# A change to a kernel

A Trainium2 kernel in Tile. Each change is traced through the code before it is run; then its result is given, and at the end why.

## The inputs

From the reference program:

~~~python
D_MODEL = 1024
BATCH = 1
SEQ = 1024
DEPTH = 2
N_META = 16
BLOCK = 128
PAD = BLOCK - N_META
MLA_HEADS = 8
MLA_NOPE = 64
MLA_ROPE = 32
MLA_QK = MLA_NOPE + MLA_ROPE
MLA_V = 64
Q_LORA = 384
KV_LORA = 256
ROPE_BASE = 10000.0
FOX_HEADS = 8
FOX_DIM = 64
CONV_WIDTH = 3
D_FF = 4 * D_MODEL
EPS = 1e-6
NEG = -1e30
N_EVEN = (DEPTH + 1) // 2
N_ODD = DEPTH // 2
ATTN_SPLITS = (Q_LORA, KV_LORA, MLA_ROPE, FOX_HEADS * FOX_DIM, FOX_HEADS * FOX_DIM, FOX_HEADS * FOX_DIM, FOX_HEADS)
ATTN_IN = Q_LORA + KV_LORA + MLA_ROPE + 3 * FOX_HEADS * FOX_DIM + FOX_HEADS
MIX_OUT = MLA_HEADS * MLA_V + FOX_HEADS * FOX_DIM
kernel_name = "hybrid_mla_fox_shortconv_trunk"
_drawn_inputs = setup_inputs
def setup_inputs(seed: int = 0) -> dict:
    key = jax.random.key(seed)
    ks = iter(jax.random.split(key, 32))
    def nrm(shape, scale):
        return jax.random.normal(next(ks), shape, jnp.float32) * scale
    def gain(shape):
        return 1.0 + 0.02 * jax.random.normal(next(ks), shape, jnp.float32)
    out_scale = (2.0 * DEPTH) ** -0.5
    return {
        "x": nrm((BATCH, SEQ, D_MODEL), 1.0),
        "meta_tokens": nrm((N_META, D_MODEL), 1.0),
        "g_mix": gain((DEPTH, D_MODEL)),
        "g_mlp": gain((DEPTH, D_MODEL)),
        "w_in_attn": nrm((N_EVEN, D_MODEL, ATTN_IN), D_MODEL ** -0.5),
        "g_cq": gain((N_EVEN, Q_LORA)),
        "w_uq": nrm((N_EVEN, Q_LORA, MLA_HEADS * MLA_QK), Q_LORA ** -0.5),
        "g_ckv": gain((N_EVEN, KV_LORA)),
        "w_ukv": nrm((N_EVEN, KV_LORA, MLA_HEADS * (MLA_NOPE + MLA_V)), KV_LORA ** -0.5),
        "g_q_mla": gain((N_EVEN, MLA_QK)),
        "g_k_mla": gain((N_EVEN, MLA_QK)),
        "g_q_fox": gain((N_EVEN, FOX_DIM)),
        "g_k_fox": gain((N_EVEN, FOX_DIM)),
        "b_forget": 2.0 + nrm((N_EVEN, FOX_HEADS), 0.1),
        "w_out_attn": nrm((N_EVEN, MIX_OUT, D_MODEL), MIX_OUT ** -0.5 * out_scale),
        "w_in_conv": nrm((N_ODD, D_MODEL, 3 * D_MODEL), D_MODEL ** -0.5),
        "conv_w": nrm((N_ODD, CONV_WIDTH, D_MODEL), CONV_WIDTH ** -0.5),
        "w_out_conv": nrm((N_ODD, D_MODEL, D_MODEL), D_MODEL ** -0.5 * out_scale),
        "w_mlp_up": nrm((DEPTH, D_MODEL, D_FF), D_MODEL ** -0.5),
        "w_mlp_down": nrm((DEPTH, D_FF, D_MODEL), D_FF ** -0.5 * out_scale),
    }
def setup_inputs(seed=0):
    import zlib
    import numpy as np
    out = dict(_drawn_inputs(seed))
    spreads = {}
    factors = {'g_mix': 3.743,
     'g_mlp': 3.4,
     'g_cq': 8.0,
     'g_ckv': 8.0,
     'g_q_mla': 8.0,
     'g_k_mla': 8.0,
     'g_q_fox': 8.0,
     'g_k_fox': 8.0,
     'b_forget': 64.0}
    for name, (base, spread) in spreads.items():
        noise = np.random.default_rng([zlib.crc32(name.encode()), seed]).standard_normal(out[name].shape)
        drawn = base * np.exp(spread * noise) if base else spread * noise
        out[name] = __import__('jax').numpy.asarray(drawn.astype(out[name].dtype))
    for name, factor in factors.items():
        out[name] = (out[name] * factor).astype(out[name].dtype)
    return out
~~~

## The kernel

This version passes the check below. Parts that the changes do not touch are left out, as marked.

~~~python
from contextlib import ExitStack
import numpy as np
import concourse.bass as bass
import concourse.tile as tile
from concourse import mybir
from concourse.masks import make_identity
from concourse._compat import with_exitstack
F32 = mybir.dt.float32
BF16 = mybir.dt.bfloat16
F32R = mybir.dt.float32r
AF = mybir.ActivationFunctionType
ALU = mybir.AluOpType
AX = mybir.AxisListType
PSUM = bass.MemoryType.PSUM
DRAM = bass.MemoryType.DRAM
P = 128
D = 1024
KD = 8
NM = 16
NT = 1040
C0 = 14
NC = NT - C0
NTT = 9
EPS = 1e-6
NEG = -1e30
BIG = 3.0e38
NQL, NKL = 384, 256
DFF = 4096
LAG = 3
NS = 6
NPT = 10
TT = [(P * i, P) for i in range(8)] + [(1024, 16)]
def _split(n, most):
    parts = -(-n // most)
    w = -(-n // parts)
    w += w % 2
    return [(a, min(n, a + w)) for a in range(0, n, w)]
@with_exitstack
def trunk(ctx: ExitStack, tc: tile.TileContext, a: dict, out: bass.AP):
    nc = tc.nc
    V, S, G, T = nc.vector, nc.scalar, nc.gpsimd, nc.tensor
    def mm(ps, l, r, first, last):
        T.matmul(ps, lhsT=l, rhs=r, start=first, stop=last)
    def f(t):
        return t.bitcast(F32)
    def f32r(t):
        return t.bitcast(F32R)
    const = ctx.enter_context(tc.tile_pool(name="const", bufs=1))
    small = ctx.enter_context(tc.tile_pool(name="small", bufs=3))
    S.preload_act_table_set("natural_log_exp_and_others")
    ident = const.tile([P, P], F32, name="ident")
    make_identity(nc, ident)
    ones = const.tile([P, P], F32, name="ones")
    G.memset(ones, 1.0)
    gain = const.tile([P, 4, KD], F32, name="gain")
    nc.sync.dma_start(out=gain, in_=a["gain"])
    def rsqrt(out, var, n, scale, shape, tag, pool=small, w=None):
        e = V
        v = pool.tile(shape, F32, name="rs" + tag + "v")[:n]
        v = v if w is None else v[:, :w]
        e.tensor_scalar(out=v, in0=var, scalar1=scale, scalar2=EPS, op0=ALU.mult, op1=ALU.add)
        y = pool.tile(shape, F32, name="rs" + tag + "y")[:n]
        y = y if w is None else y[:, :w]
        S.activation(out=y, in_=v, func=AF.Ln)
        S.activation(out=y, in_=y, func=AF.Exp, scale=-0.5)
        t = pool.tile(shape, F32, name="rs" + tag + "t")[:n]
        t = t if w is None else t[:, :w]
        e.tensor_tensor(out=t, in0=y, in1=y, op=ALU.mult)
        e.tensor_tensor(out=t, in0=t, in1=v, op=ALU.mult)
        e.tensor_scalar(out=t, in0=t, scalar1=-0.5, scalar2=1.5, op0=ALU.mult, op1=ALU.add)
        e.tensor_tensor(out=out, in0=y, in1=t, op=ALU.mult)
    outs = ExitStack()
    with ExitStack() as att:
        ac = att.enter_context(tc.tile_pool(name="ac", bufs=1, side="right"))
        cs = ac.tile([P, NTT, 32], F32, name="cs")
        nc.scalar.dma_start(out=cs, in_=a["cossin"])
        grope = ac.tile([P, 2, 32], F32, name="grope")
        nc.scalar.dma_start(out=grope, in_=a["g_rope"].partition_broadcast(P))
        bfor = ac.tile([P, 8], F32, name="bfor")
        nc.scalar.dma_start(out=bfor, in_=a["b_forget"].partition_broadcast(P))
        gfox = ac.tile([P, 2, 64], F32, name="gfox")
        nc.scalar.dma_start(out=gfox, in_=a["g_fox"].partition_broadcast(P))
        gmla = ac.tile([P, 2], F32, name="gmla")
        V.memset(gmla, 1.0)
        nc.scalar.dma_start(out=gmla[0:64, :], in_=a["g_nope"])
        gc = ac.tile([P, 5], F32, name="gc")
        nc.scalar.dma_start(out=gc, in_=a["g_c"])
        V.tensor_scalar(out=gfox[:, 0], in0=gfox[:, 0], scalar1=0.125, scalar2=None, op0=ALU.mult)
        tab = []
        for w in range(2):
            tb = ac.tile([P, NTT, 4, 16], F32, name=f"tab{w}")
            g1 = grope[:, w, 0:16].unsqueeze(1).broadcast_to([P, NTT, 16])
            g2 = grope[:, w, 16:32].unsqueeze(1).broadcast_to([P, NTT, 16])
            for n, (x0, g) in enumerate(((0, g1), (0, g2), (16, g2), (16, g1))):
                V.tensor_tensor(out=tb[:, :, n, :], in0=cs[:, :, x0:x0 + 16], in1=g, op=ALU.mult)
            tab.append(tb)
        zmask = ac.tile([P, NT], BF16, name="zmask")
        G.memset(zmask, 0.0)
        G.affine_select(out=zmask[:, 912:], in_=zmask[:, 912:], compare_op=ALU.is_ge, fill=NEG, base=0,
                        pattern=[[-1, P]], channel_multiplier=1)
        identb = ac.tile([P, P], BF16, name="identb")
        V.tensor_copy(out=identb, in_=ident)
        maskb = zmask[:, 912:]
        tri = ac.tile([P, P], F32, name="tri")
        G.memset(tri, 1.0)
        G.affine_select(out=tri, in_=tri, compare_op=ALU.is_ge, fill=0.0, base=0, pattern=[[1, P]], channel_multiplier=-1)
        r = ac.tile([P, NTT], F32, name="r")
        kpe = ac.tile([P, NTT, 32], F32, name="kpe")
        sspe = ac.tile([P, NTT], F32, name="sspe")
        lat = ac.tile([P, 2, NTT], F32, name="lat")
        G.memset(lat, 1.0)
        lf = ac.tile([P, NTT, 8], F32, name="lf")
        G.memset(lf, 0.0)
        G.memset(kpe, 0.0)
        F0 = ac.tile([16, 8], F32, name="F0")
        Fq = ac.tile([P, 8, 8], F32, name="Fq")
        dr = ctx.enter_context(tc.tile_pool(name="dr", bufs=1, space=DRAM))
        frow_d = dr.tile([8, NT], F32, name="frow_d")
        c_d = dr.tile([NT, NQL + NKL], F32, name="c_d")
        mix_d = [dr.tile([P, NC], F32, name=f"mix_d{p}") for p in range(8)]
        fop_d = [dr.tile([8, P, NT], F32, name=f"fop_d{w}") for w in range(2)]
        qk_d = [dr.tile([8, P, NTT, 96], F32, name=f"qk_d{w}") for w in range(2)]
        v_d = [dr.tile([4, P, NTT, P], F32, name=f"v_d{w}") for w in range(2)]
        h_d = [dr.tile([P, NC], F32, name=f"h_d{m}") for m in range(KD)]
        op = att.enter_context(tc.tile_pool(name="op", bufs=8, side="right", reuse_waits="tile"))
        psum = att.enter_context(tc.tile_pool(name="psA", bufs=1, space=PSUM))
        banks = {"sc": 3, "tr": 3, "pq": 1, "av": 1}
        def bank(tag):
            return psum.tile([P, 512], F32, name=tag, bufs=banks[tag])
        with ExitStack() as s1:
            hg = s1.enter_context(tc.tile_pool(name="hg", bufs=1, side="right"))
            wst = s1.enter_context(tc.tile_pool(name="wst", bufs=4, side="right"))
            wsp = s1.enter_context(tc.tile_pool(name="wsp", bufs=11, side="right"))
            jk = s1.enter_context(tc.tile_pool(name="jk", bufs=2, side="right"))
            def weight(name, N, k):
                raw = wst.tile([P, 512], F32, name="wraw")[:, :N]
                nc.sync.dma_start(out=raw, in_=a[name][:, k, :])
                h = wsp.tile([P, 512], F32R, name="wH")[:, :N]
                l = wsp.tile([P, 512], F32R, name="wL")[:, :N]
                V.tensor_copy(out=h, in_=raw)
                G.tensor_tensor(out=l, in0=raw, in1=f(h), op=ALU.subtract)
                return h, l
            def weights(name, N):
                w = [weight(name, N, k) for k in range(KD)]
                return [x[0] for x in w], [x[1] for x in w]
            xs = ExitStack()
            xp = xs.enter_context(tc.tile_pool(name="xp", bufs=1))
            acc = [xp.tile([P, 9 * P], F32, name=f"acc{n}") for n in range(2)]
# ... lines 149 to 152 left out
            for k in range(KD):
                xk = xp.tile([P, NT], F32, name="xk", bufs=3)
                nc.sync.dma_start(out=xk, in_=a["xT"][k])
                W0.append(weight("w_g0", 296, k))
                h = hg.tile([P, NT], F32R, name=f"hgH{k}")
                l = hg.tile([P, NT], F32R, name=f"hgL{k}")
# ... lines 159 to 161 left out
                sq = xp.tile([P, NT], F32, name="xsq", bufs=2)
                S.activation(out=sq, in_=xk, func=AF.Square)
                (G, V)[k % 2].tensor_tensor(out=acc[k % 2][:, :NT], in0=acc[k % 2][:, :NT], in1=sq, op=ALU.add)
                H.append(h)
                L.append(l)
# ... lines 167 to 169 left out
            pss = bank("av")
            V.tensor_tensor(out=acc[0], in0=acc[0], in1=acc[1], op=ALU.add)
            for i in range(NTT):
                mm(pss[:, i:i + 1], acc[0][:, P * i:P * i + P], ones[:, 0:1], True, True)
            rsqrt(r, pss[:, 0:NTT], P, 1.0 / D, [P, NTT], "r")
            xs.close()
            r2 = small.tile([P, NTT], F32, name="r2", bufs=1)
            V.tensor_tensor(out=r2, in0=r, in1=r, op=ALU.mult)
            def project(i, WH, WL, N):
                t0, m = TT[i]
                ps = bank("sc")[:m, :N]
                n = 0
                for k in range(KD):
                    for x, w in ((H, WH), (H, WL), (L, WH)):
                        mm(ps, x[k][:, t0:t0 + m], w[k], n == 0, n == 23)
                        n += 1
                return ps
            def latent(ps, i, m, n, c0, which):
                j = jk.tile([P, 512], F32, name="jk")[:m, :n]
                S.activation(out=j, in_=ps, func=AF.Square, accum_out=lat[:m, which, i:i + 1])
                j = jk.tile([P, 512], F32, name="cr")[:m, :n]
                V.tensor_copy(out=j, in_=ps)
                nc.sync.dma_start(out=c_d[TT[i][0]:TT[i][0] + m, c0:c0 + n], in_=j)
            W = [x[0] for x in W0], [x[1] for x in W0]
            for i, (t0, m) in enumerate(TT):
                ps = part[i] if i < 7 else project(i, *W, 296)
                latent(ps[:, 0:NKL], i, m, NKL, NQL, 1)
                V.tensor_scalar(out=kpe[:m, i, :], in0=ps[:, 256:288], scalar1=r[:m, i:i + 1], scalar2=None, op0=ALU.mult)
                V.scalar_tensor_tensor(out=lf[:m, i, :], in0=ps[:, 288:296], scalar=r[:m, i:i + 1], in1=bfor[:m],
                                       op0=ALU.mult, op1=ALU.add)
            fx = ExitStack()
            fp = fx.enter_context(tc.tile_pool(name="fp", bufs=1, reuse_waits="tile"))
            sh = [P, NTT, 8]
            az = fp.tile(sh, F32, name="az", bufs=1)
            V.tensor_scalar(out=az, in0=lf, scalar1=-1.0, scalar2=None, op0=ALU.mult)
            V.tensor_tensor(out=az, in0=az, in1=lf, op=ALU.max)
            V.tensor_scalar(out=lf, in0=lf, scalar1=0.0, scalar2=None, op0=ALU.min)
            S.activation(out=az, in_=az, func=AF.Exp, scale=-1.0)
            den = fp.tile(sh, F32, name="den", bufs=1)
            V.tensor_scalar(out=den, in0=az, scalar1=2.0, scalar2=None, op0=ALU.add)
            V.reciprocal(out=den, in_=den)
            V.tensor_tensor(out=az, in0=az, in1=den, op=ALU.mult)
            s2 = fp.tile(sh, F32, name="s2", bufs=1)
            V.tensor_tensor(out=s2, in0=az, in1=az, op=ALU.mult)
            V.tensor_scalar(out=den, in0=s2, scalar1=1.0 / 17, scalar2=1.0 / 15, op0=ALU.mult, op1=ALU.add)
            for c in (13, 11, 9, 7, 5, 3, 1):
                V.tensor_tensor(out=den, in0=den, in1=s2, op=ALU.mult)
                V.tensor_scalar(out=den, in0=den, scalar1=1.0 / c, scalar2=None, op0=ALU.add)
            V.tensor_tensor(out=den, in0=den, in1=az, op=ALU.mult)
            V.scalar_tensor_tensor(out=lf, in0=den, scalar=-2.0, in1=lf, op0=ALU.mult, op1=ALU.add)
            j = fp.tile([P, NTT, 32], F32, name="pesq", bufs=1)
            V.tensor_tensor(out=j, in0=kpe, in1=kpe, op=ALU.mult)
            V.tensor_reduce(out=sspe, in_=j, axis=AX.X, op=ALU.add)
            kro = fp.tile([P, NTT, 32], F32, name="kro", bufs=1)
            V.tensor_tensor(out=kro, in0=kpe, in1=tab[1][:, :, 0:2, :].rearrange("p t a b -> p t (a b)"), op=ALU.mult)
            for w in range(2):
                V.tensor_tensor(out=j[:, :, 16 * w:16 * w + 16], in0=kpe[:, :, 16 - 16 * w:32 - 16 * w],
                                in1=tab[1][:, :, 2 + w, :], op=ALU.mult)
            V.tensor_tensor(out=kpe[:, :, 0:16], in0=kro[:, :, 0:16], in1=j[:, :, 0:16], op=ALU.subtract)
            V.tensor_tensor(out=kpe[:, :, 16:32], in0=kro[:, :, 16:32], in1=j[:, :, 16:32], op=ALU.add)
            W = weights("w_g1", NQL)
            for i, (t0, m) in enumerate(TT):
                ps = project(i, *W, NQL)
                latent(ps, i, m, NQL, 0, 0)
            for w, n in ((0, NQL), (1, NKL)):
                V.tensor_tensor(out=lat[:, w], in0=lat[:, w], in1=r2, op=ALU.mult)
                rsqrt(lat[:, w], lat[:, w], P, 1.0 / n, [P, NTT], "r")
                V.tensor_tensor(out=lat[:, w], in0=lat[:, w], in1=r, op=ALU.mult)
            frow = fp.tile([8, NT], F32, name="frow", bufs=1)
            pre = fp.tile([P, NTT, 8], F32, name="pre", bufs=1)
            G.memset(pre[:, 0, :], 0.0)
            for i in range(1, NTT):
                G.tensor_tensor(out=pre[:, i, :], in0=pre[:, i - 1, :], in1=lf[:, i - 1, :], op=ALU.add)
            pq = bank("av")
            for i0, i1 in ((0, 4), (4, 8), (8, 9)):
                ps = bank("tr")
                n = 0
                for i in range(i0, i1):
                    m = TT[i][1]
                    mm(ps[0:8, n:n + m], lf[:, i, :], tri[:, :m], True, False)
                    mm(ps[0:8, n:n + m], pre[:, i, :], ones[:, :m], False, True)
                    n += m
# ... lines 252 to 260 left out
            fs = s1.enter_context(tc.tile_pool(name="fs", bufs=2, reuse_waits="tile"))
            late = []
            def turn(w, t0, m, hl):
                ts = fs.tile([P, 8, P], F32, name="ts")
                for h0 in (0, 4):
                    pt = bank("tr")
                    for h in range(4):
                        T.transpose(pt[:, P * h:P * h + m], f(hl)[:, h0 + h, :], ident[:m, :m])
                    o = f32r(ts)[:, h0:h0 + 4, :m]
                    x = pt.rearrange("p (h t) -> p h t", t=P)[:, :, :m]
                    if h0:
                        V.tensor_copy(out=o, in_=x)
# ... lines 273 to 275 left out
            for w in range(2):
                W = weights(f"w_g{2 + w}", 512)
                for i, (t0, m) in enumerate(TT):
                    ps = project(i, *W, 512)
                    j = jk.tile([P, 512], F32, name="jk")[:m]
                    S.activation(out=j, in_=ps, func=AF.Square)
                    ss = small.tile([P, 8], F32, name="fss")[:m]
                    V.tensor_reduce(out=ss, in_=j.rearrange("p (h d) -> p h d", d=64), axis=AX.X, op=ALU.add)
                    V.tensor_scalar(out=ss, in0=ss, scalar1=r2[:m, i:i + 1], scalar2=None, op0=ALU.mult)
                    rr = small.tile([P, 8], F32, name="frr")[:m]
                    rsqrt(rr, ss, m, 1.0 / 64, [P, 8], "f")
                    V.tensor_scalar(out=rr, in0=rr, scalar1=r[:m, i:i + 1], scalar2=None, op0=ALU.mult)
                    x = jk.tile([P, 512], F32, name="cr")[:m].rearrange("p (h d) -> p h d", d=64)
                    V.tensor_tensor(out=x, in0=ps.rearrange("p (h d) -> p h d", d=64),
                                    in1=rr.unsqueeze(2).broadcast_to([m, 8, 64]), op=ALU.mult)
                    G.tensor_tensor(out=x, in0=x, in1=gfox[:m, w].unsqueeze(1).broadcast_to([m, 8, 64]), op=ALU.mult)
                    hl = fs.tile([P, 8, P], F32R, name="hl", bufs=3)[:m]
                    S.copy(out=hl[:, :, 0:64], in_=x)
                    G.tensor_tensor(out=hl[:, :, 64:128], in0=x, in1=f(hl)[:, :, 0:64], op=ALU.subtract)
                    late.append((w, t0, m, hl))
                    if len(late) > 2:
                        turn(*late.pop(0))
            W = weights("w_g4", 512)
            for i, (t0, m) in enumerate(TT):
                ps = project(i, *W, 512)
                if late:
                    turn(*late.pop(0))
                x = jk.tile([P, 512], F32, name="cr")[:m]
                S.activation(out=x, in_=ps, func=AF.Copy, scale=r[:m, i:i + 1])
                nc.scalar.dma_start(out=v_d[0].rearrange("r p i d -> p r i d")[:m, :, i], in_=x.rearrange("p (r d) -> p r d", d=P))
        tm = att.enter_context(tc.tile_pool(name="tm", bufs=2, side="right", reuse_waits="tile"))
        awork = att.enter_context(tc.tile_pool(name="awork", bufs=1, side="right", reuse_waits="tile"))
        Sb = [awork.tile([P, 9 * P], F32, name=f"Sb{n}") for n in range(NS)]
        for t in Sb:
            G.memset(t, 0.0)
        scount = [0]
        S0 = awork.tile([16, 16, 16], F32, name="S0")
        bias0 = awork.tile([16, 8, 16], F32, name="bias0")
        MS = 96.0 ** -0.5
        hq, vt = {}, {}
        def operand():
            return op.tile([P, NT], F32, name="op")
        def tokens(t, src):
            nc.sync.dma_start(out=t[:, 0:8], in_=src[:, 0:8])
            nc.sync.dma_start(out=t[0:16, 8], in_=src[0:16, 8])
        def values_load(h):
            if h % 2 == 0:
                vt[h // 2] = tm.tile([P, NTT, P], F32, name="v")
                tokens(vt[h // 2], v_d[1 - h // 8][h % 8 // 2])
        def first_scores(h, bias0, scale):
            ps = bank("sc")
            pp = hq[h][0]
            for x, (Q, K) in enumerate(pp):
                mm(ps[:, :256], Q[:, 0:P], K[:, 0:256], x == 0, x == len(pp) - 1)
            V.scalar_tensor_tensor(out=S0[:, h, :], in0=ps[0:16, 0:16], scalar=scale, in1=bias0, op0=ALU.mult, op1=ALU.add)
        def fox_prep(h):
            values_load(h)
# ... lines 333 to 342 left out
            b = bias0[:, w, :]
            V.tensor_tensor(out=b, in0=nf[0:16, 0:16], in1=zmask[0:16, 912:928], op=ALU.add)
            V.tensor_scalar(out=b, in0=b, scalar1=F0[:, w:w + 1], scalar2=None, op0=ALU.add)
            first_scores(h, b, 1.0)
        def mla_prep(h):
# ... lines 348 to 350 left out
            for w in range(2):
                x.append(tm.tile([P, NTT, 96], F32, name=f"tm{w}"))
# ... lines 353 to 365 left out
                                           op0=ALU.mult, op1=ALU.subtract)
                    yield
                ops += [h_[:96], l_[:96]]
            qH, qL, kH, kL = ops
            hq[h] = [(qH, kH), (qH, kL), (qL, kH)], None
            first_scores(h, zmask[0:16, 912:928], MS)
        def softmax(h, j):
            pp, nf = hq[h]
            fox = nf is not None
            nk = NM + P * j
            q0 = NM + P * (j - 1)
            sb = Sb[scount[0] % NS]
            scount[0] += 1
            mx = small.tile([P, 4], F32, name="mx", bufs=6)
            n = 0
            for c0, c1 in _split(nk, 512):
                ps = bank("sc")
                w = max(c1 - c0, 256)
                dg = fox and c1 > q0
                for x, (Q, K) in enumerate(pp):
                    mm(ps[:, :w], Q[:, q0:q0 + P], K[:, c0:c0 + w], x == 0, x == len(pp) - 1 and not dg)
                if dg:
                    d = max(c0, q0)
                    mm(ps[:, d - c0:c1 - c0], identb, maskb[:, d - q0:c1 - q0], False, True)
                b = nf[:, c0:c1] if fox else zmask[:, 912 - q0 + c0:912 - q0 + c1]
                V.tensor_tensor_reduce(
                    out=sb[:, c0:c1], in0=ps[:, :c1 - c0], in1=b, scale=-1.0 if fox else -MS,
                    scalar=BIG if n == 0 else mx[:, n - 1:n], op0=ALU.add, op1=ALU.min, accum_out=mx[:, n:n + 1])
                n += 1
            nm = mx[:, n - 1:n]
            if fox:
                t = Fq[:, j - 1, h - 8:h - 7]
                nm = small.tile([P, 1], F32, name="nm", bufs=6)
                V.tensor_scalar(out=nm, in0=mx[:, n - 1:n], scalar1=t, scalar2=t, op0=ALU.subtract, op1=ALU.add)
            ls = small.tile([P, 1], F32, name="ls", bufs=6)
            S.activation(out=sb[:, :nk], in_=sb[:, :nk], func=AF.Exp, bias=nm, scale=-1.0, accum_out=ls)
            V.reciprocal(out=ls, in_=ls)
            G.tensor_scalar(out=sb[:, :nk], in0=sb[:, :nk], scalar1=ls, scalar2=1.0, op0=ALU.mult, op1=ALU.mult)
            return sb
        pts = {}
        def transposes(h, j, sb):
            base = 0 if j < 5 else 4
            halves = ((base + 1, base + 4), (base + 2, base + 3))
            x = 0 if j in halves[0] else 1
            if j == base + 1:
                pts[h] = [[awork.tile([P, 3, 256], F32, name="pt", bufs=NPT) for _ in range(-(-(hv[1] + 1) // 3))]
                          for hv in halves]
            pt, jj = pts[h][x], halves[x].index(j)
            for b0 in range(0, j + 1, 3):
                b1 = min(j + 1, b0 + 3)
                ps = bank("tr")
                for b in range(b0, b1):
                    T.transpose(ps[:, P * (b - b0):P * (b - b0) + P], sb[:, P * b:P * b + P], ident)
                o = pt[b0 // 3][:, :b1 - b0, P * jj:P * jj + P]
                i = ps[:, :P * (b1 - b0)].rearrange("p (b q) -> p b q", q=P)
                if (j + b0 // 3) % 3 == 0:
                    V.tensor_copy(out=o, in_=i)
                else:
                    S.copy(out=o, in_=i)
            if j == base + 4:
                values(h, halves, pts.pop(h))
        def values(h, halves, pt):
            av = bank("av")
            v = vt[h // 2]
            plans = [[(i, P, 0, 256) for i in range(ja)] + [(i, P, 128, 256) for i in range(ja, jb)]
                     + [(ja, 16, 96, 128), (jb, 16, 224, 256)] for ja, jb in halves]
            for n in range(max(len(p) for p in plans)):
                for x in range(2):
                    if n < len(plans[x]):
                        i, rows, a0, a1 = plans[x][n]
                        mm(av[64 * x:64 * x + 64, a0:a1], v[:rows, i, 64 * (h % 2):64 * (h % 2) + 64],
                           pt[x][i // 3][:rows, i % 3, a0:a1], n == 0, n == len(plans[x]) - 1)
            o = awork.tile([P, 256], F32, name="mixo", bufs=3)
            S.copy(out=o, in_=av[:, 0:256])
            dst = mix_d[h // 2][64 * (h % 2):64 * (h % 2) + 64]
            c = 2 + P * (halves[0][0] - 1)
            nc.scalar.dma_start(out=dst[:, c:c + 512].rearrange("p (y q) -> p y q", q=P)[:, 0::3, :],
                                in_=o[0:64].rearrange("p (y q) -> p y q", q=P))
            nc.scalar.dma_start(out=dst[:, c + P:c + 3 * P], in_=o[64:128])
        def first_attend(h0):
            s0 = S0[:, h0:h0 + 8, :]
            v0 = awork.tile([16, 4, P], F32, name="v0")
            nc.sync.dma_start(out=v0, in_=v_d[1 - h0 // 8].rearrange("r p i d -> p r i d")[0:16, :, 0])
            mx0 = small.tile([16, 8], F32, name="mx0", bufs=1)
            V.tensor_reduce(out=mx0, in_=s0, axis=AX.X, op=ALU.max)
            V.tensor_tensor(out=s0, in0=s0, in1=mx0.unsqueeze(2).broadcast_to([16, 8, 16]), op=ALU.subtract)
            S.activation(out=s0, in_=s0, func=AF.Exp)
            V.tensor_reduce(out=mx0, in_=s0, axis=AX.X, op=ALU.add)
            V.reciprocal(out=mx0, in_=mx0)
            V.tensor_tensor(out=s0, in0=s0, in1=mx0.unsqueeze(2).broadcast_to([16, 8, 16]), op=ALU.mult)
            ps = bank("tr")
            for h in range(8):
                T.transpose(ps[0:16, 16 * h:16 * h + 16], s0[:, h, :], ident[:16, :16])
            pt0 = awork.tile([16, 8, 16], F32, name="pt0")
# ... lines 460 to 465 left out
            o = awork.tile([P, 8], F32, name="mix0", bufs=1)
# ... lines 467 to 469 left out
        lat2 = ac.tile([P, 2, NTT], F32, name="lat2")
        spe = ac.tile([P, 2, NTT], F32, name="spe")
        V.tensor_tensor(out=lat2, in0=lat, in1=lat, op=ALU.mult)
        V.tensor_scalar(out=lat2, in0=lat2, scalar1=1.0 / 96, scalar2=None, op0=ALU.mult)
        V.memset(spe, EPS)
        V.tensor_scalar(out=spe[:, 1], in0=sspe, scalar1=1.0 / 96, scalar2=EPS, op0=ALU.mult, op1=ALU.add)
        def latent_heads():
            with ExitStack() as st:
                mw = st.enter_context(tc.tile_pool(name="mw", bufs=2, reuse_waits="tile"))
                for which, (k0, K, d) in enumerate(((0, 3, 96), (3, 2, 64))):
                    n4 = (4 * 96, 512)[which]
                    WH = mw.tile([P, 2304], F32R, name="mwH", bufs=1)[:, :2 * K * n4].rearrange("p (k n) -> p k n", k=K)
                    WL = mw.tile([P, 2304], F32R, name="mwL", bufs=1)[:, :2 * K * n4].rearrange("p (k n) -> p k n", k=K)
                    for k in range(K):
                        raw = mw.tile([P, 1024], F32, name="mraw")[:, :2 * n4]
# ... lines 485 to 488 left out
                        yield
                    cs_ = [None] * (NTT + 1)
                    def turn(i):
                        t0, m = TT[i]
                        cn = mw.tile([P, NQL], F32, name="cn")[:m, :P * K]
# ... lines 494 to 497 left out
                        cH = mw.tile([P, 3, P], F32R, name="cH")[:, :K, :m]
                        cL = mw.tile([P, 3, P], F32R, name="cL")[:, :K, :m]
# ... lines 500 to 504 left out
                    for i, (t0, m) in enumerate(TT):
                        if i + 1 < NTT:
                            turn(i + 1)
                            yield
                        cH, cL = cs_[i]
                        qk = mw.tile([P, 8, 96], F32, name="qk")[:m]
                        ss = small.tile([P, 8], F32, name="mss")[:m]
                        if which:
                            vv = mw.tile([P, 512], F32, name="vv")[:m]
                        for quad in range(2):
# ... lines 515 to 522 left out
                            j = mw.tile([P, NQL], F32, name="mjk")[:m, :4 * d].rearrange("p (h d) -> p h d", d=d)
                            S.activation(out=j, in_=x, func=AF.Square)
                            S.copy(out=qk[:, hs, :d], in_=x)
                            if which:
                                S.activation(out=vv[:, 256 * quad:256 * quad + 256], in_=ps[:, 256:512], func=AF.Copy,
                                             scale=lat[:m, 1, i:i + 1])
                            V.tensor_reduce(out=ss[:, hs], in_=j, axis=AX.X, op=ALU.add)
                            yield
                        V.tensor_scalar(out=ss, in0=ss, scalar1=lat2[:m, which, i:i + 1], scalar2=spe[:m, which, i:i + 1],
                                        op0=ALU.mult, op1=ALU.add)
                        y, t, rr = [small.tile([P, 8], F32, name="m" + n)[:m] for n in "ytr"]
                        S.activation(out=y, in_=ss, func=AF.Ln)
                        S.activation(out=y, in_=y, func=AF.Exp, scale=-0.5)
                        V.tensor_tensor(out=t, in0=y, in1=y, op=ALU.mult)
                        V.tensor_tensor(out=t, in0=t, in1=ss, op=ALU.mult)
                        V.tensor_scalar(out=t, in0=t, scalar1=-0.5, scalar2=1.5, op0=ALU.mult, op1=ALU.add)
                        V.scalar_tensor_tensor(out=rr, in0=y, scalar=lat[:m, which, i:i + 1], in1=t, op0=ALU.mult, op1=ALU.mult)
                        G.tensor_tensor(out=qk[:, :, :d], in0=qk[:, :, :d], in1=rr.unsqueeze(2).broadcast_to([m, 8, d]), op=ALU.mult)
                        if which:
                            V.tensor_tensor(out=rr, in0=y, in1=t, op=ALU.mult)
                            G.tensor_tensor(out=qk[:, :, 64:96], in0=kpe[:m, i, :].unsqueeze(1).broadcast_to([m, 8, 32]),
                                            in1=rr.unsqueeze(2).broadcast_to([m, 8, 32]), op=ALU.mult)
                            nc.scalar.dma_start(out=v_d[1].rearrange("r p i d -> p r i d")[:m, :, i],
                                                in_=vv.rearrange("p (r d) -> p r d", d=P))
                        else:
                            x1, x2 = qk[:, :, 64:80], qk[:, :, 80:96]
                            tb = [tab[0][:m, i, n, :].unsqueeze(1).broadcast_to([m, 8, 16]) for n in range(4)]
                            t1 = mw.tile([P, 8, 16], F32, name="t1")[:m]
                            t2 = mw.tile([P, 8, 16], F32, name="t2")[:m]
# ... lines 552 to 555 left out
                            G.tensor_tensor(out=x1, in0=x1, in1=t1, op=ALU.subtract)
                            G.tensor_tensor(out=x2, in0=x2, in1=t2, op=ALU.add)
                        nc.scalar.dma_start(out=qk_d[which].rearrange("h p i d -> p h i d")[:m, :, i], in_=qk)
                        yield
        ALL = [(0, 342), (342, 684), (684, 1026)]
        op_ = None
        def mix(p, c0, c1):
            if c0 == 0:
                mixes[p] = [op_.tile([P, NC], F32R, name=n, bufs=4) for n in ("mixH", "mixL")]
            x = op_.tile([P, NC], F32, name="mixr", bufs=2)[:, c0:c1]
            nc.sync.dma_start(out=x, in_=mix_d[p][:, c0:c1])
            h, l = [t[:, c0:c1] for t in mixes[p]]
            S.copy(out=h, in_=x)
            G.tensor_tensor(out=l, in0=x, in1=f(h), op=ALU.subtract)
        mixes = {}
        def w_out(m, half):
            raw = op_.tile([P, 4, P], F32, name="woraw", bufs=2)
            nc.sync.dma_start(out=raw, in_=a["w_out_attn"][m, half])
            h = op_.tile([P, 4, P], F32R, name="woH", bufs=4)
            l = op_.tile([P, 4, P], F32R, name="woL", bufs=4)
            V.tensor_copy(out=h, in_=raw)
            (G if half else V).tensor_tensor(out=l, in0=raw, in1=f(h), op=ALU.subtract)
            return h, l
        def half_out(ps, w, half, c0, c1, ks=range(4)):
            for k in ks:
                H, L = mixes[4 * half + k]
                for n, (x, y) in enumerate(((H, w[0]), (L, w[0]), (H, w[1]))):
                    mm(ps, y[:, k, :], x[:, c0:c1], k == 0 and n == 0, k == 3 and n == 2)
        def partial(m, ps, src, c0, c1):
            x = op_.tile([P, 342], F32, name="hx", bufs=2)
            nc.sync.dma_start(out=x, in_=src)
            V.tensor_tensor(out=x, in0=x, in1=ps, op=ALU.add)
            nc.scalar.dma_start(out=h_d[m][:, c0:c1], in_=x)
        def fox_out():
            for p in range(4, 8):
                mix(p, 0, NC)
                yield
            for m in range(KD):
                w = w_out(m, 1)
                for c0, c1 in ALL:
                    ps = bank("pq")[:, :342]
                    half_out(ps, w, 1, c0, c1)
                    partial(m, ps, a["xT"][m][:, C0 + c0:C0 + c1], c0, c1)
                    yield
            for _ in range(8):
                yield
            for p in range(3):
                mix(p, 0, NC)
                yield
        heads = list(range(8, 16)) + list(range(8))
        units = [(h, j) for h in heads for j in range(1, 9)]
        def prep(h):
            return fox_prep(h) if h >= 8 else mla_prep(h)
        for _ in prep(8):
            pass
        pend = []
        fill, rate, credit = latent_heads(), 77 / 55, 0.0
        for n, h in enumerate(heads):
            if n == 7:
                for _ in fill:
                    pass
                op_ = outs.enter_context(tc.tile_pool(name="outp", bufs=1, reuse_waits="tile"))
            if n == 8:
                fill, rate, credit = fox_out(), 28 / 48, 0.0
            nxt = prep(heads[n + 1]) if n < 15 else iter(())
            for j in range(1, 9):
                for half in range(2):
                    if half == 0:
                        pend.append((h, j, softmax(h, j)))
                    elif len(pend) > LAG:
                        transposes(*pend.pop(0))
                        next(nxt, None)
                    credit += rate / 2
                    if credit >= 1:
                        next(fill, None)
                        credit -= 1
            for _ in nxt:
                pass
            if n in (6, 14):
                first_attend(8 if n == 6 else 0)
        for _ in fill:
            pass
        mix(3, 0, 514)
# ... lines 639 to 641 left out
        for m in range(KD):
            x = op_.tile([P, 342], F32, name="hf", bufs=8)
            nc.scalar.dma_start(out=x, in_=h_d[m][:, 0:342])
            first.append(x)
        for m in range(KD):
            w = w_out(m, 0)
            ps = bank(("sc", "pq", "sc", "sc")[m % 4])[:, :342]
            half_out(ps, w, 0, 0, 342)
            V.tensor_tensor(out=first[m], in0=first[m], in1=ps, op=ALU.add)
        mix(3, 514, NC)
    res = ctx.enter_context(tc.tile_pool(name="res", bufs=1, side="right", reuse_waits="tile"))
    mp = ctx.enter_context(tc.tile_pool(name="mp", bufs=8, space=PSUM))
    hn = ctx.enter_context(tc.tile_pool(name="hn", bufs=1, side="right", reuse_waits="tile"))
    hT = [res.tile([P, NC], F32, name=f"hT{k}") for k in range(KD)]
    REAL = [(2, 514), (514, 1026)]
    FOUR = [(2, 258), (258, 514), (514, 770), (770, 1026)]
    def wload(src):
        raw = wp.tile([P, KD, P], F32, name="raw", bufs=2)
        nc.sync.dma_start(out=raw, in_=src.rearrange("p (a b) -> p a b", b=P))
        h = wp.tile([P, KD, P], F32R, name="wH")
        l = wp.tile([P, KD, P], F32R, name="wL")
        V.tensor_copy(out=h, in_=raw)
        G.tensor_tensor(out=l, in0=raw, in1=f(h), op=ALU.subtract)
        return h, l
    def down(acts, wts, chunks, last=None, pool=None):
        def one(m, c0, c1):
            ps = mp.tile([P, 512], F32, name="mp")[:, :c1 - c0]
            n, most = 0, 3 * len(acts)
            for (xH, xL), (wH, wL) in zip(acts, wts):
                for x, w in ((xH, wH), (xL, wH), (xH, wL)):
                    mm(ps, w[:, m, :], x[:, c0:c1], n == 0, n == most - 1)
                    n += 1
            V.tensor_tensor(out=hT[m][:, c0:c1], in0=hT[m][:, c0:c1], in1=ps, op=ALU.add)
        if last is None:
            for m in range(KD):
                for c in chunks:
                    one(m, *c)
        else:
            for n, c in enumerate(chunks):
                for m in range(KD):
                    one(m, *c)
                    last[0](pool, m, *c)
                    if n > 0 and m == 6:
                        last[1](*chunks[n - 1])
            return lambda: last[1](*chunks[-1])
    nx = {}
    def follow(gi):
        H = [hn.tile([P, NC], F32R, name=f"nH{k}") for k in range(KD)]
        L = [hn.tile([P, NC], F32R, name=f"nL{k}") for k in range(KD)]
        R = hn.tile([P, NC], F32, name="R")
        nx.update(H=H, L=L, R=R)
        sums = {}
        def one(pool, m, c0, c1):
# ... lines 695 to 699 left out
            if m == 0:
                sums[c0] = hn.tile([P, 342], F32, name="sums", bufs=3)[:, :c1 - c0]
                S.activation(out=sums[c0], in_=x, func=AF.Square)
            else:
                sq = pool.tile([P, 512], F32, name="q")[:, :c1 - c0]
                S.activation(out=sq, in_=x, func=AF.Square)
                G.tensor_tensor(out=sums[c0], in0=sums[c0], in1=sq, op=ALU.add)
        def scale(c0, c1):
            w = c1 - c0
            ps = mp.tile([P, 512], F32, name="mp")[:, :w]
            mm(ps, ones, sums.pop(c0), True, True)
            rsqrt(R[:, c0:c1], ps, P, 1.0 / D, [P, 342], "n", hn, w)
        return one, scale
    one, scale = follow(1)
    dq = outs.enter_context(tc.tile_pool(name="dq", bufs=2, reuse_waits="tile"))
# ... lines 715 to 719 left out
    for m in range(KD):
        w = w_out(m, 0)
        for c0, c1 in ALL[1:]:
            ps = mp.tile([P, 512], F32, name="mp")[:, :342]
            half_out(ps, w, 0, c0, c1)
            V.tensor_tensor(out=hT[m][:, c0:c1], in0=hT[m][:, c0:c1], in1=ps, op=ALU.add)
            one(dq, m, c0, c1)
    scale(*ALL[0])
    scale(*ALL[1])
    rest = lambda: scale(*ALL[2])
    outs.close()
    wp = ctx.enter_context(tc.tile_pool(name="wp", bufs=5, reuse_waits="tile"))
# ... lines 732 to 734 left out
    def up(H, L, w, c0, c1):
        ps = mp.tile([P, 512], F32, name="mp")[:, :c1 - c0]
        n = 0
        for k in range(KD):
            for x, y in ((H, w[0]), (L, w[0]), (H, w[1])):
                mm(ps, y[:, k, :], x[k][:, c0:c1], n == 0, n == 23)
                n += 1
        return ps
    def layer(gi, dchunks, lchunks, count, act, rows, last, rest):
        H, L, R = nx["H"], nx["L"], nx["R"]
        with ExitStack() as st:
            pool = st.enter_context(tc.tile_pool(name="act", bufs=4))
            tmp = st.enter_context(tc.tile_pool(name="atmp", bufs=4 if gi % 2 else 2))
            pend = None
            for c in range(count // 2 + 1):
# ... lines 750 to 752 left out
                if pend is not None:
                    wts = [wload(rows[2 * c - 2]), wload(rows[2 * c - 1])]
                    if c < count // 2:
                        down(pend, wts, dchunks)
# ... lines 757 to 761 left out
    def mlp(i, chunks, lchunks, last, rest):
        def act(H, L, R, pool, tmp, m, rest):
            w = wload(a[f"w_up{i}"][m])
            aH = pool.tile([P, NC], F32R, name="aH")
            aL = pool.tile([P, NC], F32R, name="aL")
            for c0, c1 in chunks:
# ... lines 768 to 770 left out
                q = tmp.tile([P, 512], F32, name="q")[:, :c1 - c0]
# ... lines 772 to 776 left out
        return layer(2 * i + 1, chunks, lchunks, DFF // P, act, a[f"w_down{i}"], last, rest)
    rest = mlp(0, ALL, ALL, lambda: follow(2), rest)
    if "h1" in a:
        for p in range(8):
            nc.sync.dma_start(out=a["h1"][p], in_=hT[p])
    cw = const.tile([P, KD, 3], F32, name="cw")
    nc.scalar.dma_start(out=cw, in_=a["conv_w"])
    def conv(H, L, R, pool, tmp, m, rest):
        aH = pool.tile([P, NC], F32R, name="aH")
        aL = pool.tile([P, NC], F32R, name="aL")
        g = tmp.tile([P, NC], F32, name="cg", bufs=1)
        b = tmp.tile([P, NC], F32, name="cb", bufs=1)
# ... lines 789 to 791 left out
        for c0, c1 in ALL:
            t = tmp.tile([P, 342], F32, name="ct")
# ... lines 794 to 800 left out
        for c0, c1 in REAL:
            y = tmp.tile([P, 512], F32, name="q")
            V.tensor_scalar(out=y, in0=g[:, c0:c1], scalar1=cw[:, m, 2:3], scalar2=None, op0=ALU.mult)
            for d in (1, 2):
                V.scalar_tensor_tensor(out=y, in0=g[:, c0 - d:c1 - d], scalar=cw[:, m, 2 - d:3 - d], in1=y,
                                       op0=ALU.mult, op1=ALU.add)
            V.tensor_tensor(out=y, in0=y, in1=b[:, c0:c1], op=ALU.mult)
            S.copy(out=aH[:, c0:c1], in_=y)
            (V if m == KD - 1 else G).tensor_tensor(out=aL[:, c0:c1], in0=y, in1=f(aH)[:, c0:c1], op=ALU.subtract)
        return aH, aL
    rest = layer(2, REAL, FOUR, KD, conv, a["w_out_conv"], lambda: follow(3), rest)
    if "h2" in a:
        for p in range(8):
            nc.sync.dma_start(out=a["h2"][p], in_=hT[p])
    def nothing(*_):
        pass
    def store(_, m, c0, c1):
        nc.scalar.dma_start(out=out[m, :, c0 - 2:c1 - 2], in_=hT[m][:, c0:c1])
    mlp(1, REAL, FOUR, lambda: (store, nothing), rest)
def layouts(x, meta_tokens, g_mix, g_mlp, w_in_attn, g_cq, w_uq, g_ckv, w_ukv, g_q_mla, g_k_mla, g_q_fox, g_k_fox,
            b_forget, w_out_attn, w_in_conv, conv_w, w_out_conv, w_mlp_up, w_mlp_down):
    def blocks(w):
        return w.reshape(-1, P, w.shape[1]).transpose(1, 0, 2)
    def tiles(w):
        return w.reshape(KD, P, -1, P).transpose(2, 1, 0, 3).reshape(-1, P, D)
# ... lines 826 to 852 left out
def kernel(**inputs):
    import concourse.bacc as bacc
    from concourse.bass_utils import run_bass_kernel_spmd
    arrays = layouts(**{n: np.asarray(v) for n, v in inputs.items()})
    nc = bacc.Bacc("TRN2", target_bir_lowering=False, num_devices=1)
    aps = {n: nc.dram_tensor(n, v.shape, mybir.dt.from_np(v.dtype), kind="ExternalInput").ap() for n, v in arrays.items()}
    out = nc.dram_tensor("out_0_dram", (KD, P, 1024), F32, kind="ExternalOutput").ap()
    with tile.TileContext(nc, schedule_with_timeline_sim=True) as tc:
        trunk(tc, aps, out)
    r = run_bass_kernel_spmd(nc, [arrays], core_ids=[0])
    return np.ascontiguousarray(np.asarray(r.results[0]["out_0_dram"]).reshape(D, 1024).T)[None]
~~~

## The check

Each version is built for the chip and then run in the instruction-level simulator with its race detector on. The run must end, and the outputs must be finite and agree with the reference within bounds. A version can fail by a data race, a semaphore race, a deadlock, NaN or inf, wrong values, a read of memory that it has not written, or a refusal by the build. The simulator fills memory that was never written with NaN and refuses most reads of bytes that still belong to an earlier tile. Tile gives a tile its slot at its first write; tiles of one tag take their slots in the order in which the code first writes them, while other ready work may be reordered; a deadlock over slots is found when the kernel is built.

## Change 1, to the kernel above

~~~diff
--- before.py
+++ after.py
@@ -616,7 +616,7 @@
                     pass
                 op_ = outs.enter_context(tc.tile_pool(name="outp", bufs=1, reuse_waits="tile"))
             if n == 8:
-                fill, rate, credit = fox_out(), 28 / 48, 0.0
+                fill, rate, credit = fox_out(), 1, 0.0
             nxt = prep(heads[n + 1]) if n < 15 else iter(())
             for j in range(1, 9):
                 for half in range(2):
~~~

### Trace

1. The diff has one hunk. At `if n == 8:` the `rate` used for `fox_out()` goes from 28/48 to 1. No shape, tag or operand changes. What moves is the program point at which each resumption of `fox_out` is issued. That touches `op_` tags `mixr`, `mixH`, `mixL`, `woraw`, `woH`, `woL`, `hx`, PSUM tag `pq`, and DRAM tiles `mix_d[0..2]`, `mix_d[4..7]` and `h_d`.

2. Resumptions of `fox_out`. Numbers 1 to 4 run `mix(4..7, 0, NC)`. Numbers 5 to 28 run the 8 x 3 chunks of `half_out` and `partial`. Numbers 29 to 36 are the bare `yield` of `for _ in range(8)`. Numbers 37, 38 and 39 run `mix(0)`, `mix(1)` and `mix(2)`.

3. Pace before. Each unit (h, j) adds `rate / 2` twice, so 28/48 a unit. Resumption 37 needs 37 * 48/28 = 63.4 units, so it falls in unit 64, which is n=15, j=8. Resumptions 38 and 39 come in the closing `for _ in fill`.

4. Pace after. `credit += rate / 2` gives 0.5 at half 0 and 1.0 at half 1, so `next(fill, None)` runs once a unit, at half 1. Resumption 1 is n=8, j=1; resumption 28 is n=11, j=4; resumption 37 is unit 37, n=12, j=5. Resumptions 38 and 39 are n=12 at j=6 and j=7. From unit 40 on the generator is exhausted, and the default `None` makes that harmless.

5. Are the fox pairs 4 to 7 ready at n=8, j=1..4? Heads 8 to 15 occupy n=0..7. With `LAG = 3`, `len(pend) > LAG` pops the unit three back, so (15, 8) is popped at n=8, j=3 half 1, before `next(fill)` in the same half. `mix(7)` is resumption 4, at j=4, so it follows `values(15, ...)`. `first_attend(8)` ran after n=6. This closes, with one unit to spare.

6. Slots: do `mixH` and `mixL` (bufs=4) lock up when pair 0 asks for a fifth tile? Pair 4's tile is last read by `half_out(ps, w, 1, ...)` at resumption 28, which is traced earlier than 37. `mixr` has two buffers, each consumed by the `S.copy` and `G.tensor_tensor` of its own call. `pq` has one bank, drained by `partial`'s add before reuse. No cycle appears.

7. Is `mix_d[0]` complete at n=12, j=5? `mix` issues `nc.sync.dma_start(out=x, in_=mix_d[p][:, c0:c1])` with c0=0, c1=1026. `values` writes from `c = 2 + P * (halves[0][0] - 1)`, so 2:514 and 514:1026. Columns 0:2 are not among them. The only other candidate is `first_attend(0)`, called by `if n in (6, 14)` after n=14; its storing lines are partly left out, but it is not traced before n=12 in any case. So columns 0:2 of pair 0 are read with no earlier writer in the program.

8. `mix_d[1]` at n=12, j=6: heads 2 and 3 are n=10 and 11, and (3, 8) is popped at n=12, j=3. Columns 2:1026 are written; columns 0:2 are not.

9. `mix_d[2]` at n=12, j=7: this pair holds heads 4 and 5, that is n=12 and n=13. At this half 1, (4, 4) has just been popped, so `values` wrote rows 0:64, columns 2:514. Rows 64:128 belong to head 5, whose first softmax is a unit later, and columns 514:1026 of head 4 come after (4, 8). Most of the 128 x 1026 block has no writer yet.

10. Could dependency tracking repair this? Tile orders accesses by the order in which the code traces them. Here the read is traced first, so the later stores become writes that wait for the read. The order is enforced, which excludes a race, and the read gets the old bytes. Nothing earlier filled those bytes. Memory never written holds NaN.

11. Propagation. `mixes[0..2]` are not loaded again; only `mix(3, ...)` follows the loop. What `mix` loads would go through `S.copy` into `mixH`, through the G subtract into `mixL`, then through `half_out(ps, w, 0, ...)` into all 128 output rows of the affected columns, and on to `first[m]`, `hT` and `out`. Nothing on that path masks it.

12. Weighing. The build sees partly written DRAM tiles with legal operands, so no refusal follows. The fault is certain on every schedule: unwritten `mix_d` bytes are read, and they show as NaN. The nearest alternative is to name the same event as a read of unwritten memory; since these DRAM bytes carry NaN here, the forecast is that NaN stops the run.

Verdict before the run: it produces NaN or inf (chance of passing: 2 in 100).

### Result

The version produced NaN or inf.

~~~text
NonfiniteError: mix_d0_122 has 256 nan elements, 0.1949317738791423%
~~~

## Trying a fix

Step 7 found it: 256 NaN in `mix_d0_122` are 128 rows by columns 0:2, 0.1949% of 128 x 1026. The eight bare yields no longer delay `mix(0)` past `first_attend(0)`; 35 restore unit 64, and cure steps 8 and 9 for pairs 1 and 2 too.

~~~diff
--- before.py
+++ after.py
@@ -598,5 +598,5 @@
                     partial(m, ps, a["xT"][m][:, C0 + c0:C0 + c1], c0, c1)
                     yield
-            for _ in range(8):
+            for _ in range(35):
                 yield
             for p in range(3):
~~~

Bare yields become resumptions 29 to 63, so `mix(0)` is number 64, at n=15, j=8, after `first_attend(0)`; `mix(1)` and `mix(2)` fall in the closing loop, as in the passing version. The rate of 1 stays. `mix(7)` comes at n=8, j=4, one unit after (15, 8) is popped. Slots and space totals are unchanged. What remains is the earlier `half_out` work, which could expose an ordering fault that NaN hid; that seems unlikely. Chance of passing: 94 in 100.

The patched version passed the check.

The run confirms that moving `mix(0)` to resumption 64 removes the NaN; the patched version was not run on a chip. It cures the fault and keeps the rate of 1 for the 24 fox chunks, but gives up the earlier loads of pairs 0 to 2. The count of 35 leaves slack: 28 would give unit 57, just after `first_attend(0)`. Those loads could also stand beside `mix(3, 0, 514)`. Neither was run. The stores of `first_attend(0)` are in left-out lines.

## Why change 1 failed

Tile takes dependencies from the order in which the code traces accesses, so each range of `mix_d` must be stored in that order before `mix` loads it. `fox_out` has no guard for this: before the change only the pace of 28/48 a unit together with the eight bare yields put pairs 0 to 2 behind their last writers. The patch keeps the rate of 1 and restores that order by the number of yields alone.

A chip would likely be harmed (not run): the load would pick up whatever DRAM held, and for pair 2 most of the block, so outputs would be wrong.

The trace in hindsight. The forecast of NaN was right, and step 7 decided it. Step 9 has one false count: "whose first softmax is a unit later"; from n=12, j=7 (unit 39) head 5 starts at unit 41, two units later. Its conclusion stands. Step 7's link to `first_attend` and step 11's "only `mix(3, ...)` follows the loop" lean on left-out lines. The failing run's message names pair 0 alone, so it does not test steps 8, 9 and 11. The patched version has none of the three early reads. The result shows that the check names such a read as NaN, not as a refused access.

To carry over. When a change alters the pace or the yields of a generator that issues reads, recompute the unit of each resumption and compare it with the unit of the last writer of every range, in rows and columns, that it reads. In Tile a read traced before its writer is faithfully ordered first.
